# A change to a kernel

A Trainium2 kernel in raw Bass. Each change is traced through the code before it is run; then its result is given, and at the end why.

## The inputs

From the reference program:

~~~python
D_MODEL = 2048
BATCH = 1
SEQ = 256
DEPTH = 1
N_MIXERS = 3
PLE_DIM = 256
NORM_EPS = 1e-6
NEG_INF = -1e30
TINY = 1e-30
Q_BLOCK = 128
N_BUCKETS = 32
BUCKET_MAX_DIST = 2048
N_BIAS_HEADS = 16
LRU_WIDTH = D_MODEL
LRU_BLOCKS = 8
LRU_BLOCK_W = LRU_WIDTH // LRU_BLOCKS
CONV_W = 4
LRU_C = 8.0
DIL_PATTERNS = ((128, 1), (512, 4), (2048, 16))
N_DIL = len(DIL_PATTERNS)
DIL_HEADS = 16
DIL_HEAD_DIM = 64
DIL_WIDTH = DIL_HEADS * DIL_HEAD_DIM
DIL_IN_COLS = N_DIL * 3 * DIL_WIDTH + DIL_WIDTH
NSA_HEADS = 16
NSA_KV_GROUPS = 4
NSA_REP = NSA_HEADS // NSA_KV_GROUPS
NSA_HEAD_DIM = 128
NSA_WIDTH = NSA_HEADS * NSA_HEAD_DIM
NSA_KV_WIDTH = NSA_KV_GROUPS * NSA_HEAD_DIM
CMP_BLOCK = 32
CMP_STRIDE = 16
CMP_HIDDEN = 512
SEL_BLOCK = 64
SEL_TOPK = 16
WIN = 512
SEL_QCHUNK = 16
FORCE_BONUS = 1e4
NSA_SPLITS = (NSA_WIDTH,) + (NSA_KV_WIDTH,) * 6 + (3 * NSA_HEADS, NSA_WIDTH)
NSA_IN_COLS = sum(NSA_SPLITS)
CTX_LEN = 256
GRID_W = 64
D_CONV = D_MODEL // 2
CONV_WIDTH = 31
def setup_inputs(seed=0):
    out = dict(first_inputs(seed))
    for name, value in second_inputs(seed + 1).items():
        if name != "x":
            out[name + "_2"] = value
    return out
def setup_inputs(seed=0):
    import zlib
    import numpy as np
    out = dict(_drawn_inputs(seed))
    spreads = {}
    factors = {'a_b_r': 23.717,
     'a_b_i': 8.0,
     'ctx_2': 8.0,
     'c_ctx_2': 8.0,
     'b_mod_2': 2.765,
     'norm_pre_mix_2': 4.624,
     'norm_post_mix_2': 6.061,
     'norm_pre_mlp_2': 5.13,
     'norm_post_mlp_2': 6.042,
     'conv_dw_b_2': 42.97,
     'conv_ln_g_2': 52.377,
     'conv_ln_b_2': 200.0,
     'hgrn_lb_logits_2': 8.0,
     'hgrn_norm_g_2': 7.763}
    for name, (base, spread) in spreads.items():
        noise = np.random.default_rng([zlib.crc32(name.encode()), seed]).standard_normal(out[name].shape)
        drawn = base * np.exp(spread * noise) if base else spread * noise
        out[name] = jnp.asarray(drawn.astype(out[name].dtype))
    for name, factor in factors.items():
        out[name] = (out[name] * factor).astype(out[name].dtype)
    return out
~~~

## The kernel

This version passes the check below. Parts that the changes do not touch are left out, as marked.

~~~python
from contextlib import ExitStack
import numpy as np
import concourse.bass as bass
from concourse import mybir
F32 = mybir.dt.float32
FR = mybir.dt.float32r
U8 = mybir.dt.uint8
ALU = mybir.AluOpType
ACT = mybir.ActivationFunctionType
AX_X = mybir.AxisListType.X
P = 128
T = 256
D = 2048
KT = D // P
BLK = 1024
NF = 7
NB = 4
LA = 2
GBANKS = 4
KB = 256
PARAMS = [
    ("norm_pre", 16), ("norm_post", 16), ("conv_w", 64), ("conv_b", 16), ("b_r", 16), ("b_i", 16),
# ... lines 23 to 25 left out
PCOL = {}
# ... lines 27 to 30 left out
NPARAM = _at
NCONST = 128 + 4
STAT = {n: i + 1 for i, n in enumerate(
    ["x", "y1", "x2", "ctx", "cmean", "cvar", "ro0", "ro1", "ro2", "ro3", "y2", "x3", "out"])}
RECIP = {n: i + 1 for i, n in enumerate(n for n in STAT if n != "cmean")}
NORMED = {"ux": 0, "um": 1, "uc": 2, "u2": 3}
SQUARES = {"aout": 0, "pleg": 1, "wout": 2, "mlp2": 3}
PARTS_OF = {"small_params": 6, "recurrence": 16, "prepare_ctx": 26, "conv_branch": 46, "conv_split": 8,
            "ctx_decayed": 8, "ctx_states": 18, "hgrn": 27, "readout": 7}
HALVES = ("mlp1", "mlp2")
AFTER = {"xb": 2, "gate": 2, "pleg": 1, "cg": 1, "ff": 1, "fb": 1, "gc": 1, "gh": 2, "mlp1": 2}
def timetable():
    blocks, order, steps = [], [], []
    mods = [i for i in range(192) if i // 8 not in (0, 1, 2, 3, 20)]
    spread = [i for i in range(192) if i // 8 in (0, 2, 3)]
    paused = [False]
    def add(kind, name, index, los=(0, BLK), arg=None):
        order.append((kind, index if arg is None else arg))
        for lo in los:
            blocks.append({"of": "w", "name": name, "index": index, "lo": lo})
    def add_mod(n, until):
        for _ in range(n):
            if mods and mods[0] % 8 == 0 and not paused[0] and mods[0] > 64:
                paused[0] = True
                return
            paused[0] = False
            if mods and mods[0] < until:
                blocks.append({"of": "v", "name": "mod", "index": mods.pop(0), "lo": 0})
    def add_spread():
        if spread:
            i = spread.pop(0)
            blocks.append({"of": "p", "name": "mod", "index": i, "lo": 0, "fill": False, "first": i % 8 == 0,
                           "last": i % 8 == 7})
    def add_pair(kind, name, one, two, fill=(0, 0, 0), after=0):
        order.append((kind, (one, two)))
        cg, kp0, kp1 = fill
        ring = [{"of": "w", "name": name, "index": index, "lo": lo} for lo in (0, BLK) for index in (one, two)]
        ring[after:after] = [{"of": "p", "name": "mod", "index": 8 * cg + kp, "lo": 0, "fill": True,
                              "first": kp == kp0, "last": kp == kp1 - 1} for kp in range(kp0, kp1)]
        blocks.extend(ring)
    add_pair("xb", "a_in", 0, 1)
    for j in range(1, 8):
        for n in range(2):
            add("xb", "a_in", 2 * j + n)
            if j > 1 or n:
                add_spread()
        if j % 2 == 0:
            add("gates", "a_gates", j // 2 - 1)
    for j in range(16):
        add("gate", "a_in", 16 + j)
        if j == 1:
            add("gates", "a_gates", 3)
        add_spread()
        add_mod(int(j % 2 or j == 14), 64)
    for j in range(16):
        add("aout", "a_out", j)
        add_mod(1, 64)
    for j in range(4):
        add("plep", "ple_p", j, (0,))
    add_pair("pleg", "ple_g", 0, 1, (1, 0, 8), 4)
    for j in range(2, 16):
        add("pleg", "ple_g", j)
        add_mod(j % 2, 64)
    add_pair("cv", "w_in", 40, 41, (20, 0, 4), 2)
    for t in range(42, 56):
        add("cv" if t < 48 else "cg", "w_in", t)
        add_mod(int(t < 48), 160)
    for t in range(24):
        add("i" if t < 8 else "ff" if t < 16 else "fb", "w_in", t)
        add_mod(0 if t < 8 else 2 if t < 16 else 4, 160)
    for t in range(24, 32):
        add("q", "w_in", t)
    for t in range(32, 40):
# ... lines 104 to 114 left out
    for j in range(16):
        add("wout", "w_out", j)
        add_mod(((2, 2, 2, 1) * 3 + (2, 2, 1, 0))[j], 160)
    assert mods[0] >= 160
    for q in range(4):
        if q == 0:
            add_pair("mlp1", "mlp1", 0, 1, (20, 4, 8))
        for j in range(2 if q == 0 else 0, 16):
            add("mlp1", "mlp1", 16 * q + j)
        for j in range(16):
            add("mlp2", "mlp2", 4 * j + q, arg=(q, j))
            add_mod(1, 192)
    assert not mods and not spread
    count = {"w": 0, "v": 0, "p": 0}
# ... lines 129 to 133 left out
    st = {"issued": 0, "ready": 0, "at": 0, "bank": 0, "split": 0, "used": 0, "hold": 0, "prod": 0,
          "stride": 2, "since": 0, "open": None, "first_prod": []}
    used_at = []
    rows, chains, background, beside, calls, finished = [], [], [], [], {}, set()
    def next_bank():
        g = st["bank"] % GBANKS
        st["bank"] += 1
        uses[g] += 1
        return g, uses[g]
    def close():
        cg = st["open"]
        st["open"] = None
        n = 2 if cg < 8 else 1
        for v in range(n):
            closes.append((cg, v, *next_bank()))
        steps.append(("close", cg))
    def end_row():
        while rows:
            row_step()
    def row_step():
        cg, n, last = rows[0]
        rows[0][1] += 1
        if n == 0:
            rows_at.append((cg, last, any(r[0] == cg for r in rows_at)))
        if n != 1:
            steps.append(("row", len(rows_at) - 1, {0: 0, 2: 1, 3: 2}[n]))
        if n == 3:
            rows.pop(0)
# ... lines 162 to 178 left out
    def mods_done(lo, hi):
        if st["open"] is not None and lo <= st["open"] < hi:
            close()
        if any(lo <= r[0] < hi for r in rows):
            end_row()
    def load_ahead():
        while st["issued"] < min(st["ready"] + NF, len(blocks)):
            steps.append(("load", st["issued"]))
            st["issued"] += 1
    def prepare(fill=0, ahead=LA):
        while st["ready"] < len(blocks) and (st["split"] <= st["used"] + ahead or fill):
            i = st["ready"]
            b = blocks[i]
            if b["of"] == "w" and st["split"] > st["used"] + ahead:
                break
            if b["of"] == "p" and b["fill"]:
                if not fill:
                    break
                fill -= 1
            load_ahead()
            if b["of"] == "w":
                steps.append(("split", i, st["split"]))
                st["split"] += 1
            else:
                mod(i)
            st["ready"] += 1
        load_ahead()
# ... lines 206 to 219 left out
    def finish():
        while background or beside:
            step()
    def advance():
        for c in list(chains):
            c[2] += 1
            if 2 <= c[2] <= AFTER[c[0]] + 1:
                steps.append(("after", c[0], c[1], c[2] - 1))
            if c[2] == AFTER[c[0]] + 1:
                chains.remove(c)
    def settle():
        while chains:
            advance()
    def begin():
        prepare()
        advance()
        if rows and st["used"] >= st["hold"]:
            row_step()
        skip()
    def skip():
        while blocks[st["at"]]["of"] != "w":
            st["at"] += 1
    def end():
        used_at.append(st["prod"])
        st["at"] += 1
        st["used"] += 1
    def tick():
        st["since"] += 1
        if st["since"] >= st["stride"]:
            st["since"] = 0
            step()
    def product(what, n, first=True, last=True):
        at = len(steps)
        for k in range(n):
            steps.append(("prod", what, k, first and k == 0, last and k == n - 1, k == n - 1, st["used"]))
            if k + 1 < n:
                tick()
        st["prod"] += 1
        return at
    def new_tile(what):
        tile[what] = list(next_bank())
    def evac(what):
        tile[what].append(st["prod"])
        steps.append(("evac", what))
        if what[0] in AFTER:
            chains.append([what[0], what[1], 0])
    def linear(kind, j, halves=2):
        new_tile((kind, j))
        for h in range(halves):
            begin()
            product((kind, j, h), 8, first=h == 0, last=h == halves - 1)
            end()
            tick()
        evac((kind, j))
    def linear_pair(kind, js):
        for j in js:
            new_tile((kind, j))
        made = 0
        for h in range(2):
            while made < min(8 * h + 4, KT):
                steps.append(("make", kind, made))
                made += 1
            begin()
            for k in range(8):
                while made < min(8 * h + k + 5, KT):
                    steps.append(("make", kind, made))
                    made += 1
                for n, j in enumerate(js):
                    steps.append(("prod", (kind, j, h), k, h + k == 0, h == 1 and k == 7, k == 7, st["used"] + n))
            for n in range(2):
                st["prod"] += 1
                skip()
                end()
        for n, j in enumerate(js):
            tile[(kind, j)].append(st["prod"] - 1 + n)
            steps.append(("evac", (kind, j)))
            if kind in AFTER:
                chains.append([kind, j, 0])
        advance()
    steps.append(("start",))
    prepare(ahead=1)
    steps.append(("recip", "x"))
    seen = set()
    for kind, j in order:
        first = kind not in seen
        if kind == "pleg" and first:
            prepare(ahead=NB - 1)
        if first or (kind == "mlp2" and j[1] == 0):
            settle()
        seen.add(kind)
        pair = isinstance(j, tuple) and kind != "mlp2"
        if kind == "xb":
            if pair:
                linear_pair(kind, j)
                background.append(("small_params", 0))
            else:
                linear(kind, j)
            if j == 12:
                steps.append(("late",))
        elif kind == "gates":
# ... lines 320 to 342 left out
                product((kind, 4 * j + n, 0), 2)
                evac((kind, 4 * j + n))
            end()
            if first:
                steps.append(("stat", "y1"))
        elif kind == "pleg":
            if pair:
                prepare(fill=8)
                linear_pair(kind, j)
            else:
                linear(kind, j)
            if j == 5:
                steps.append(("load_ctx",))
            if j == 15:
                steps.append(("warm", 2))
        elif kind == "cv":
            if pair:
                mods_done(0, 8)
                steps.append(("gains", "mix"))
                prepare(fill=1, ahead=1)
                steps.append(("stat", "x2"))
                prepare(fill=3, ahead=1)
                linear_pair(kind, j)
                st["stride"] = 4
            else:
                linear(kind, j)
            if j == 42:
                steps.append(("keep",))
                background.append(("prepare_ctx", 0))
        elif kind == "cg":
            linear(kind, j - 48)
        elif kind == "i":
            if first:
# ... lines 376 to 398 left out
        elif kind in ("pw", "hout"):
# ... lines 400 to 402 left out
        elif kind in ("gc", "gh"):
# ... lines 404 to 407 left out
            if first:
                mods_done(8, 12)
                steps.append(("gains", "wout"))
                steps.append(("warm", 3))
            linear(kind, j)
        elif kind == "mlp1":
            if pair:
                steps.append(("stat", "y2"))
                prepare(fill=3)
                for k in range(4):
                    steps.append(("add_y2", k))
                    steps.append(("sum_x3", k))
                    if k == 0:
                        prepare(fill=1, ahead=-2)
                mods_done(12, 20)
                steps.append(("gains", "mlp"))
                prepare(ahead=NB - 1)
                steps.append(("recip", "x3"))
                linear_pair(kind, j)
            else:
                linear(kind, j)
        elif kind == "mlp2":
            if j == (3, 0):
                mods_done(20, 24)
                steps.append(("gains", "out"))
# ... lines 433 to 435 left out
    return {"steps": steps, "blocks": blocks, "tile": tile, "used": used_at, "closes": closes, "rows": rows_at}
class Once:
    def __init__(self, engine):
        self.engine, self.passed = engine, {}
    def wait_ge(self, sem, value):
        if self.passed.get(sem, 0) < value:
            self.passed[sem] = value
            self.engine.wait_ge(sem, value)
def program(nc, ins, out):
    with ExitStack() as ctx:
        build(nc, ctx, ins, out)
def build(nc, ctx, ins, out):
    plan = timetable()
    steps, blocks, tile, used = plan["steps"], plan["blocks"], plan["tile"], plan["used"]
    closes, rows = plan["closes"], plan["rows"]
    def sb(name, shape, dt):
        return ctx.enter_context(nc.sbuf_tensor(name, shape, dt))
    def sem(name):
        return ctx.enter_context(nc.semaphore(name))
    WF = sb("WF", [P, NF, BLK], F32)
    WH = sb("WH", [P, NB, BLK], FR)
    WL = sb("WL", [P, NB, BLK], FR)
    SR = sb("SR", [P, 64 * KB], FR)
    PR = sb("PR", [P, NPARAM], F32)
    CN = sb("CN", [P, NCONST], F32)
    MK = sb("MK", [P, 7, P], U8)
    ONES = sb("ONES", [P, P], F32)
    MOD = sb("MOD", [P, 96], F32)
    MODC = sb("MODC", [P, 32], F32)
    SM = sb("SM", [P, 384], F32)
    AR = sb("AR", [P, 89 * KB], F32)
    bank = [ctx.enter_context(nc.psum_tensor(f"bank{i}", [P, 512], F32)) for i in range(8)]
    DR = nc.dram_tensor("x_kept", (P, KT * T), F32, kind="Internal").ap()
# ... lines 469 to 472 left out
    w_hi, w_lo, prod, mod_v, mod_p = (sem(n) for n in ("w_hi", "w_lo", "prod", "mod_v", "mod_p"))
# ... lines 474 to 484 left out
    ps_hi, ps_lo, ds_x, ds_hi, ds_lo, x2 = (sem(n) for n in ("ps_hi", "ps_lo", "ds_x", "ds_hi", "ds_lo", "x2"))
# ... lines 486 to 497 left out
    def area(at, tiles, t=T):
        a = AR[:, int(at * KB):int(at * KB) + tiles * t]
        return a.rearrange("p (k t) -> p k t", t=t)
    def split_area(at, tiles):
        a = SR[:, int(at * KB):int(at * KB) + 2 * tiles * T]
        return a.rearrange("p (k h t) -> p k h t", h=2, t=T)
    def raw(ap):
        return ap.bitcast(F32)
    def par(name, i=0, n=1):
        return PR[:, PCOL[name] + i:PCOL[name] + i + n]
    tiny = [0]
    def small(n):
        tiny[0] += n
        assert tiny[0] <= 384
        return SM[:, tiny[0] - n:tiny[0]]
    def rs_b(rs, w):
        return bass.AP(tensor=rs.tensor, offset=rs.offset, ap=[rs.ap[0], [0, w], [1, T]])
    def flat(X):
        return X.rearrange("p k t -> p (k t)")
    def blocks_of(X, m):
        return X.rearrange("p (n two m) -> p n two m", two=2, m=m)
    def totals(Tt):
        return Tt.rearrange("p (n two) -> p n two", two=2)
    def spread(Tt, which, m):
        v = totals(Tt)[:, :, which]
        return bass.AP(tensor=v.tensor, offset=v.offset, ap=[v.ap[0], v.ap[1], [0, m]])
    def turned(X):
        return bass.AP(tensor=X.tensor, offset=X.offset + T - 1, ap=[X.ap[0], [-1, T]])
    def alternating(X, quad0, m, head):
        ap = [[2 * m, 64 // m], [512 + m, 2]]
        if m > 1:
            ap.append([1, m])
        return bass.AP(tensor=X.tensor, offset=X.offset + head * T + quad0 * P, ap=[X.ap[0]] + ap)
    ident, eps, zero_c = CN[:, 0:128], CN[:, 128:129], CN[:, 129:130]
    zeros = bass.AP(tensor=zero_c.tensor, offset=zero_c.offset, ap=[zero_c.ap[0], [0, T]])
    XT, CT, PT, BIG = area(0, 16), area(24, 16), area(56, 2), area(64, 16)
    MF = flat(area(64, 4))[:, 0:7 * P].rearrange("p (l t) -> p l t", t=P)
    MA = [AR[:, 87 * KB:89 * KB], AR[:, 62 * KB:64 * KB]]
    RW = AR[0:2, 80 * KB:82 * KB]
    SQ = [area(82, 1)[:, 0, :], area(83, 1)[:, 0, :]]
    ACC = area(84, 1)[:, 0, :]
    RSTD = [area(85, 1)[:, 0, :], area(86, 1)[:, 0, :]]
    RX = RC = RSTD[1]
    XPARTS = area(82, 4)
    UX, UC, UM, DS, PS = split_area(0, 16), split_area(32, 16), split_area(0, 16), split_area(0, 16), split_area(28, 2)
    XCf, XCs = area(32, 8), split_area(32, 8)
    RR, II, AA, T2 = area(40, 4), area(44, 4), area(48, 4), area(52, 4)
    H, GT, YS = area(16, 16), area(58, 4), split_area(32, 16)
    YO, PP = area(32, 16), area(64, 16)
# ... lines 547 to 549 left out
    CV, CO = area(66, 8), area(74, 8)
    KFc, KBc, WFc, WBc = area(66, 8), area(74, 8), area(32, 8), area(48, 8)
    CS, OH = split_area(32, 8), split_area(48, 8)
    Y1, YH, YS2, YO1, XT2 = area(66, 16), area(0, 16), split_area(32, 16), area(16, 16), area(32, 16)
    MID, YO2, MT, SQB = split_area(32, 16), area(48, 16), area(64, 4), area(0, 16)
    CXQ = area(48, 16)
    TK = [AR[:, 50 * KB:53 * KB], AR[:, 53 * KB:56 * KB]]
    KK, QQ, KD = AR[:, 40 * KB:44 * KB], AR[:, 44 * KB:48 * KB], AR[:, 48 * KB:50 * KB]
    SS, TT = AR[:, 50 * KB:54 * KB], AR[:, 54 * KB:58 * KB]
    XK = [AR[:, 84 * KB:86 * KB], KD]
# ... lines 560 to 573 left out
    def bank_of(what):
        return bank[tile[what][0]]
    def psum(what):
        return bank_of(what)[:, 0:T]
    def cross(what):
        return bank_of(what)[:, T:2 * T]
    def left(what):
        g, n, _ = tile[what]
        return free[g], n
    def full(what):
        return prod, tile[what][2]
    def sg_done(n):
        return sg_v, n + 1
    def freed(i):
        b = blocks[i]
        return {"w": w_lo, "v": mod_v, "p": mod_p}[b["of"]], b["n"]
    def mod_blocks(cg):
        return max(b["n"] for b in blocks if b["of"] == "v" and b["index"] // 8 == cg)
    def close_of(cg):
        return [(n, c) for n, c in enumerate(closes) if c[0] == cg]
    def idle(name):
        def parts(_):
            for _ in range(PARTS_OF[name]):
                yield
        return parts
    ST = {"x": (RX, T, D), "y1": (RSTD[0], T, D), "x2": (RSTD[0], T, D), "ctx": (RC, T, D), "cvar": (SQ[1], T, 1024),
# ... lines 600 to 602 left out
    NORM = {
# ... lines 604 to 608 left out
    MAKES = {"xb": "ux", "cv": "um", "mlp1": "u2"}
    def sync_program(sync):
# ... lines 611 to 613 left out
        for what, *a in steps:
# ... lines 615 to 619 left out
            elif what == "load":
                i = a[0]
                b = blocks[i]
                if i >= NF:
                    w.wait_ge(*freed(i - NF))
                sync.dma_start(WF[:, i % NF, :], ins[b["name"]][b["index"]][:, b["lo"]:b["lo"] + BLK]).then_inc(
                    landed[i % NF], 16)
            elif what == "late":
# ... lines 628 to 635 left out
            elif what == "keep":
                w.wait_ge(x2, 16)
                sync.dma_start(DR.rearrange("p (k t) -> p k t", t=T), XT).then_inc(s_keep, 16)
            elif what == "back":
# ... lines 640 to 649 left out
    def tensor_program(tensor):
        w = Once(tensor)
        def mm(o, l, r, start, stop):
            return tensor.matmul(o, l, r, start=start, stop=stop, skip_group_check=True)
        moving = {"xb": UX, "gate": UX, "aout": YS, "plep": PS, "pleg": DS, "cv": UX, "cg": UX, "i": UX, "ff": UX,
                  "fb": UX, "q": UX, "g": UX, "pw": CS, "gc": UX, "hout": OH, "gh": UX, "wout": YS2, "mlp1": UM,
                  "mlp2": MID}
        def both(X):
            return bass.AP(tensor=X.tensor, offset=X.offset, ap=[X.ap[0], [32 * KB, 2], [1, T]])
        def product(what, k, start, stop, inc, n):
            kind, j, h = what
            slot, kt, off = n % NB, 8 * h + k, k * P
            if kind != "gates":
                hi, lo = moving[kind][:, kt, 0, :], moving[kind][:, kt, 1, :]
            o = psum((kind, j))
            w.wait_ge(w_lo, n + 1)
            if start:
                g, uses, _ = tile[(kind, j)]
                w.wait_ge(free[g], uses - 1)
            if kind in ("xb", "gate"):
                w.wait_ge(n_lo, kt + 1)
            elif kind in ("cv", "cg", "q", "g", "gc", "gh"):
                w.wait_ge(n_lo, 16 + kt + 1)
            elif kind in ("i", "ff", "fb"):
                w.wait_ge(n_lo, 32 + kt + 1)
                o, hi, lo = bank_of((kind, j))[:, :], both(hi), both(lo)
            elif kind == "mlp1":
                w.wait_ge(n_lo, 48 + kt + 1)
            elif kind == "gates":
                g, b, ri, m = j
                f = 4 * g + 2 * b + k
                hi, lo, off = XCs[:, f % 8, 0, :], XCs[:, f % 8, 1, :], (ri * 2 + k) * T + m * P
                w.wait_ge(xc_lo, f + 1)
            elif kind == "aout":
                w.wait_ge(ys_lo, kt + 1)
            elif kind == "plep":
                off = k * 512 + (j % 4) * P
                w.wait_ge(ps_lo, k + 1)
            elif kind == "pleg":
                w.wait_ge(ds_lo, kt // 2 + 1)
            elif kind == "pw":
                w.wait_ge(cs_lo, kt + 1)
            elif kind == "hout":
                w.wait_ge(oh_lo, kt + 1)
            elif kind == "wout":
                w.wait_ge(ys2_lo, kt + 1)
            elif kind == "mlp2":
                w.wait_ge(mid_lo, 16 * j[0] + kt + 1)
            wh, wl = WH[:, slot, off:off + P], WL[:, slot, off:off + P]
            if kind in HALVES:
                mm(bank_of((kind, j))[:, :], wh, flat(moving[kind][:, kt, :, :]), start, False)
                last = mm(cross((kind, j)), wl, hi, False, stop)
            else:
                mm(o, wh, hi, start, False)
                mm(o, wh, lo, False, False)
                last = mm(o, wl, hi, False, stop)
            if inc:
                last.then_inc(prod, 1)
        def stat(name):
            n = STAT[name]
# ... lines 710 to 722 left out
            elif name[:2] == "ro":
                w.wait_ge(ro_a, int(name[2]) + 1)
                i = mm(bank[7][:, :], ONES[:, :], ST[name][0], True, True)
            else:
# ... lines 727 to 732 left out
        def x3_part(k):
            w.wait_ge(st_sq, STAT["y2"])
            w.wait_ge(x3_sq, k + 1)
            for n in range(4):
                i = mm(bank[7][:, 0:T], ONES[:, :], SQB[:, 4 * k + n, :], k + n == 0, k == 3 and n == 3)
            if k == 3:
                i.then_inc(st_mm, 1)
# ... lines 740 to 752 left out
        def row(n):
            w.wait_ge(s_par, 32)
            w.wait_ge(row_a, n + 1)
            w.wait_ge(row_v, n)
            for x in range(4):
                i = tensor.transpose(bank[5][:, 2 * x:2 * x + 2], RW[:, x * P:x * P + P], ident[0:2, 0:2])
            i.then_inc(row_t, 1)
        def close(cg):
            for n, (_, v, g, uses) in close_of(cg):
                w.wait_ge(s_par, 32)
                w.wait_ge(free[g], uses - 1)
                w.wait_ge(mod_v, mod_blocks(cg))
                for x in range(4):
                    i = tensor.transpose(bank[g][:, x * P:x * P + P], MA[v][:, x * P:x * P + P], ident)
                i.then_inc(close_t, 1)
        def prepare_ctx(_):
            for _ in range(9):
                yield
            stat("ctx")
            for _ in range(17):
                yield
        def conv_branch(_):
            for _ in range(39):
                yield
            stat("cmean")
            for _ in range(4):
                yield
            stat("cvar")
            for _ in range(3):
                yield
# ... lines 783 to 862 left out
        def readout(pr):
            for _ in range(3):
                yield
            stat(f"ro{pr}")
            for _ in range(4):
                yield
# ... lines 869 to 888 left out
    def scalar_program(scalar):
        w = Once(scalar)
        own = [0]
        def act(o, x, f, scale=1.0, bias=0.0):
            if f == ACT.Copy:
                return scalar.activation(o, x, f, scale=scale)
            return scalar.activation(o, x, f, scale=scale, bias=bias)
        def mark(i):
            i.then_inc(a_own, 1)
            own[0] += 1
            return own[0]
        def split(i, k):
            w.wait_ge(landed[i % NF], 16 * (i // NF + 1))
            if k >= NB:
                w.wait_ge(prod, used[k - NB])
            act(WH[:, k % NB, :], WF[:, i % NF, :], ACT.Copy).then_inc(w_hi, 1)
        def root(name):
            dst, cols, n = ST[name]
            w.wait_ge(st_mm, STAT[name])
            w.wait_ge(s_par, 32)
            act(dst, bank[7][:, 0:cols], ACT.Sqrt, scale=1.0 / n, bias=eps).then_inc(st_sq, 1)
        def normed(name, k):
            S, _, _, sh, _, tmp, _ = NORM[name]
            w.wait_ge(n_t, 16 * NORMED[name] + k + 1)
            t = tmp[:, k % 3, :]
            if sh is None:
                act(S[:, k, 0, :], t, ACT.Copy).then_inc(n_hi, 1)
            else:
                act(S[:, k, 0, :], t, ACT.Identity, bias=sh(k)).then_inc(n_hi, 1)
        def make(kind, k):
# ... lines 919 to 926 left out
            if kind == "cv":
                w.wait_ge(*full(("pleg", 15)))
            if kind == "mlp1":
                w.wait_ge(*full(("gh", 15)))
# ... lines 931 to 945 left out
        def evac(what):
# ... lines 947 to 949 left out
            if kind == "xb":
                w.wait_ge(s_par, 32)
                w.wait_ge(xc_lo, j - 7)
                w.wait_ge(h_done, 4 * (j // 4 - 1))
                act(XCf[:, j % 8, :], ps, ACT.Identity, scale=par("conv_w", 48 + j), bias=par("conv_b", j)).then_inc(
                    cv_a, 1)
            elif kind == "gates":
# ... lines 957 to 959 left out
                act((RR if ri == 0 else II)[:, ft % 4, :], ps, ACT.Sigmoid,
                    bias=par("b_r" if ri == 0 else "b_i", ft)).then_inc(leave, 1)
            elif kind == "gate":
                w.wait_ge(ys_lo, j - 1)
                act(GT[:, 2 + j % 2, :], ps, ACT.Sigmoid).then_inc(ga, 1)
            elif kind in ("aout", "wout"):
                w.wait_ge(h_done, 16)
# ... lines 967 to 970 left out
                if kind == "aout":
                    act(YO[:, j, :], ps, ACT.Copy, scale=par("norm_post", j)).then_inc(leave, 1)
                else:
                    act(YO1[:, j, :], ps, ACT.Copy, scale=gga[:, j:j + 1]).then_inc(leave, 1)
            elif kind == "plep":
                w.wait_ge(mk_ok, 1)
                act(PP[:, j, :], ps, ACT.Copy).then_inc(leave, 1)
            elif kind == "pleg":
                w.wait_ge(x2, j - 1)
                act(area(58 + j % 2, 1)[:, 0, :], ps, ACT.Sigmoid).then_inc(leave, 1)
            elif kind == "cv":
                w.wait_ge(x2, 16)
                act(CV[:, j - 40, :], ps, ACT.Copy).then_inc(leave, 1)
            elif kind in ("cg", "gc"):
                n = j + (8 if kind == "gc" else 0)
                if kind == "cg":
                    w.wait_ge(acc, 28)
                w.wait_ge(*sg_done(n - 2))
                act(SQ[n % 2], ps, ACT.Sigmoid).then_inc(leave, 1)
            elif kind == "i":
                if j == 0:
# ... lines 992 to 994 left out
                act(Vx[:, j, :], bank_of(what)[:, 0:T], ACT.Copy)
                act(Vc[:, j, :], bank_of(what)[:, T:2 * T], ACT.Copy).then_inc(leave, 1)
            elif kind in ("ff", "fb"):
                X, C = (Fx, Fc) if kind == "ff" else (Bx, Bc)
                act(X[:, j, :], bank_of(what)[:, 0:T], ACT.Sigmoid)
                act(C[:, j, :], bank_of(what)[:, T:2 * T], ACT.Sigmoid).then_inc(leave, 1)
            elif kind in ("q", "g"):
                if kind == "g":
                    w.wait_ge(k_ok, 2)
                act((Qx if kind == "q" else Gx)[:, j, :], ps, ACT.Sigmoid).then_inc(sg_a, 1)
            elif kind == "pw":
                w.wait_ge(ctx_c, 8)
                act(Y1[:, j, :], ps, ACT.Copy).then_inc(leave, 1)
            elif kind == "hout":
                w.wait_ge(oh_lo, 8)
                act(YH[:, j, :], ps, ACT.Copy).then_inc(leave, 1)
            elif kind == "gh":
                if j < 2:
                    w.wait_ge(*sg_done(23))
                w.wait_ge(ys2_v, j - 1)
                act(SQ[j % 2], ps, ACT.Sigmoid).then_inc(leave, 1)
            elif kind == "mlp1":
                if j < 2:
# ... lines 1018 to 1020 left out
            elif kind == "mlp2":
                q, t = j
                y = YO2[:, t, :]
                if q == 0:
                    act(y, ps, ACT.Copy).then_inc(y2_a, 1)
                if q == 3:
                    w.wait_ge(*left(what))
# ... lines 1028 to 1054 left out
        def row(n):
            w.wait_ge(mod_p, rows[n][1])
            w.wait_ge(row_t, n)
            if n == len(rows) - 1:
                w.wait_ge(ys2_lo, 16)
            elif n == len(rows) - 2:
                w.wait_ge(x2, 16)
            act(RW, bank[6][0:2, :], ACT.Copy).then_inc(row_a, 1)
        def small_params(_):
            w.wait_ge(sp_v, 1)
            act(el, al, ACT.Exp, scale=-1.0).then_inc(sp_a, 1)
            for _ in range(4):
                yield
            w.wait_ge(sp_v, 2)
            act(le, le, ACT.Exp).then_inc(sp_a, 1)
            yield
            yield
# ... lines 1072 to 1121 left out
        def conv_split(_):
            for _ in range(4):
                yield
            w.wait_ge(co_ok, 1)
            w.wait_ge(*full(("fb", 7)))
            for t in range(8):
                act(CS[:, t, 0, :], CO[:, t, :], ACT.Copy).then_inc(cs_hi, 1)
                if t % 2:
                    yield
# ... lines 1131 to 1229 left out
    def vector_program(vector):
# ... lines 1231 to 1233 left out
        def tt(o, a, b, op):
            return vector.tensor_tensor(o, a, b, op)
        def ts(o, a, s1, s2, op1, op2=None):
            return vector.tensor_scalar(o, a, s1, s2, op1, op2) if op2 is not None else vector.tensor_scalar(
                o, a, s1, s2, op1)
        def stt(o, a, s, b, op1, op2):
            return vector.scalar_tensor_tensor(o, a, s, b, op1, op2)
        def mark(i):
            i.then_inc(v_own, 1)
            own[0] += 1
            return own[0]
        def marked():
            w.wait_ge(v_own, own[0])
        def split(i, k):
            w.wait_ge(w_hi, k + 1)
            tt(WL[:, k % NB, :], WF[:, i % NF, :], raw(WH[:, k % NB, :]), ALU.subtract).then_inc(w_lo, 1)
# ... lines 1250 to 1272 left out
        def close(cg):
            for n, (_, v, g, uses) in close_of(cg):
                w.wait_ge(close_t, n + 1)
                dst = (MOD if v == 0 else MODC)[:, 4 * cg:4 * cg + 4]
                vector.tensor_reduce(dst, bank[g][:, :].rearrange("p (x k) -> p x k", k=P), AX_X, ALU.add).then_inc(
                    free[g], 1)
                w.wait_ge(free[g], uses)
                added[cg] = mark(tt(dst, dst, par("b_mod", 4 * cg, 4), ALU.add))
        def row(n):
            cg, _, more = rows[n]
            w.wait_ge(row_t, n + 1)
            if more:
                w.wait_ge(row_v, n)
            cols = bank[5][:, 0:8].rearrange("p (x v) -> p x v", v=2)
            for v in range(2 if cg < 8 else 1):
                dst = (MOD if v == 0 else MODC)[:, 4 * cg:4 * cg + 4]
                i = tt(dst, cols[:, :, v], dst if more else par("b_mod", 4 * cg, 4), ALU.add)
            i.then_inc(row_v, 1)
        def mods_in(lo, hi):
            w.wait_ge(row_v, max((n + 1 for n, r in enumerate(rows) if lo <= r[0] < hi), default=0))
            w.wait_ge(v_own, max((at for cg, at in added.items() if lo <= cg < hi), default=0))
# ... lines 1294 to 1307 left out
        def inverse(name):
            dst = ST[name][0]
            w.wait_ge(st_sq, STAT[name])
            vector.reciprocal(dst, dst).then_inc(st_rs, 1)
# ... lines 1312 to 1314 left out
            def low(k):
                t = tmp[:, k % 3, :]
                w.wait_ge(n_hi, at + k + 1)
                if sh is None:
                    tt(S[:, k, 1, :], t, raw(S[:, k, 0, :]), ALU.subtract).then_inc(n_lo, 1)
                else:
                    stt(S[:, k, 1, :], t, sh(k), raw(S[:, k, 0, :]), ALU.add, ALU.subtract).then_inc(n_lo, 1)
# ... lines 1322 to 1334 left out
        def make(kind, k):
            if kind != "pleg":
                normed(MAKES[kind], k)
            elif k % 2 == 0:
                w.wait_ge(st_rs, RECIP["y1"])
                w.wait_ge(*left(("aout", 15)))
                mark(tt(YO[:, k:k + 2, :], YO[:, k:k + 2, :], rs_b(RSTD[0], 2), ALU.mult))
                marked()
                tt(XT[:, k:k + 2, :], XT[:, k:k + 2, :], YO[:, k:k + 2, :], ALU.add).then_inc(ds_x, 1)
                w.wait_ge(ds_hi, k // 2 + 1)
                tt(DS[:, k:k + 2, 1, :], XT[:, k:k + 2, :], raw(DS[:, k:k + 2, 0, :]), ALU.subtract).then_inc(ds_lo, 1)
        def evac(what):
            kind, j = what
            ps, leave = psum(what), left(what)[0]
            if kind == "xb":
                xc = XCf[:, j % 8, :]
                w.wait_ge(cv_a, j + 1)
                for tap in (2, 1, 0):
                    s = 3 - tap
                    if tap < 2:
                        marked()
                    i = stt(xc[:, s:], ps[:, 0:T - s], par("conv_w", tap * 16 + j), xc[:, s:], ALU.mult, ALU.add)
                    if tap:
                        mark(i)
                    else:
                        i.then_inc(leave, 1)
            elif kind == "gate":
                w.wait_ge(ga, j + 1)
                w.wait_ge(h_done, j + 1)
                tt(GT[:, j % 2, :], ps, H[:, j, :], ALU.mult).then_inc(leave, 1)
            elif kind in ("q", "g"):
                s = (Qx if kind == "q" else Gx)[:, j, :]
                w.wait_ge(sg_a, j + 1 + (8 if kind == "g" else 0))
                stt(s, ps, float(P) ** -0.5 if kind == "q" else 1.0, s, ALU.mult, ALU.mult).then_inc(leave, 1)
            elif kind == "mlp2":
                q, t = j
                y = YO2[:, t, :]
                w.wait_ge(*full(what))
                if q == 0:
                    w.wait_ge(y2_a, t + 1)
                else:
                    w.wait_ge(*left(("mlp2", (q - 1, t))))
                    mark(tt(y, y, ps, ALU.add))
                    marked()
                tt(y, y, cross(what), ALU.add).then_inc(leave, 1)
        def after(kind, j, n):
            if kind == "xb" and n == 2:
                w.wait_ge(xc_hi, j + 1)
                tt(XCs[:, j % 8, 1, :], XCf[:, j % 8, :], raw(XCs[:, j % 8, 0, :]), ALU.subtract).then_inc(xc_lo, 1)
            elif kind == "gate" and n == 1:
                w.wait_ge(*left((kind, j)))
                tt(GT[:, j % 2, :], GT[:, j % 2, :], GT[:, 2 + j % 2, :], ALU.mult).then_inc(gz, 1)
            elif kind == "gate":
                w.wait_ge(ys_hi, j + 1)
                tt(YS[:, j, 1, :], GT[:, j % 2, :], raw(YS[:, j, 0, :]), ALU.subtract).then_inc(ys_lo, 1)
            elif kind == "pleg":
                s = area(58 + j % 2, 1)[:, 0, :]
                w.wait_ge(*left((kind, j)))
                mark(tt(s, s, PP[:, j, :], ALU.mult))
                marked()
                w.wait_ge(ds_x, 8)
                tt(XT[:, j, :], XT[:, j, :], s, ALU.add).then_inc(x2, 1)
            elif kind == "cg":
                w.wait_ge(*left((kind, j)))
# ... lines 1399 to 1472 left out
            def inputs(k):
                w.wait_ge(dec, 4 * g + k + 1)
                tt(II[:, k, :], II[:, k, :], XCf[:, 4 * (g % 2) + k, :], ALU.mult)
                return stt(RR[:, k, :], T2[:, k, :], 1.0, RR[:, k, :], ALU.add, ALU.mult)
# ... lines 1477 to 1562 left out
        def conv_split(_):
            for _ in range(4):
                yield
            for t in range(8):
                w.wait_ge(cs_hi, t + 1)
                tt(CS[:, t, 1, :], CO[:, t, :], raw(CS[:, t, 0, :]), ALU.subtract).then_inc(cs_lo, 1)
                if t % 2:
                    yield
# ... lines 1571 to 1725 left out
    def pool_program(pool):
        w = Once(pool)
        pool.memset(ONES[:, :], 1.0).then_inc(ones_ok, 1)
        for group in range(4):
            for ft in range(1, 15):
                w.wait_ge(sq, 16 * group + ft + 1)
                w.wait_ge(acc, 14 * group + ft - 1)
                pool.tensor_tensor(ACC, ACC, SQ[ft % 2], ALU.add).then_inc(acc, 1)
# ... lines 1734 to 1739 left out
def masks():
    s = np.arange(P)[:, None]
    t = np.arange(P)[None, :]
    return np.stack([((s // (2 << l) == t // (2 << l)) & (s // (1 << l) != t // (1 << l))).astype(np.float32)
                     for l in range(7)], axis=1)
def kernel(**inputs):
# ... lines 1746 to 1748 left out
    def feat(x):
        return x.reshape(-1, P).T
    def tokens(x):
        return np.ascontiguousarray(x.T.reshape(-1, P, T).transpose(1, 0, 2).reshape(P, -1))
    def tiles(w, cols):
        k, n = w.shape
        return np.ascontiguousarray(
            w.reshape(k // P, P, n // cols, cols).transpose(2, 1, 0, 3).reshape(n // cols, P, -1))
    vec = {
        "norm_pre": a["norm_pre"][0], "norm_post": a["norm_post"][0], "conv_w": a["a_conv_w"][0].reshape(-1),
        "conv_b": a["a_conv_b"][0], "b_r": a["a_b_r"][0].reshape(-1), "b_i": a["a_b_i"][0].reshape(-1),
        "lam": a["a_lam"][0], "c": a["c_2"][0], "cc": a["c_ctx_2"], "b_mod": a["b_mod_2"][0],
        "npm": a["norm_pre_mix_2"][0], "nqm": a["norm_post_mix_2"][0], "npl": a["norm_pre_mlp_2"][0],
        "nql": a["norm_post_mlp_2"][0], "dw_w": a["conv_dw_w_2"][0].reshape(-1), "dw_b": a["conv_dw_b_2"][0],
        "ln_g": a["conv_ln_g_2"][0], "ln_b": a["conv_ln_b_2"][0], "lb": a["hgrn_lb_logits_2"].reshape(-1),
# ... lines 1764 to 1767 left out
    consts[:, P] = 1e-6
    wr = np.stack([a["a_w_r"][0], a["a_w_i"][0]]).reshape(2, 4, 2, 2, P, T)
    arrays = {
        "xT": tokens(a["x"][0]), "ctxT": tokens(a["ctx_2"][0]), "pT": tokens(a["p"][0, 0]),
        "params": np.ascontiguousarray(np.concatenate([feat(vec[n]) for n, _ in PARAMS], axis=1)),
        "consts": consts, "masks": np.ascontiguousarray(masks()),
        "a_in": tiles(a["a_w_in"][0], P),
        "a_gates": np.ascontiguousarray(wr.transpose(1, 4, 2, 0, 3, 5).reshape(4, P, 2048)),
        "a_out": tiles(a["a_w_out"][0], P),
        "ple_g": tiles(a["ple_w_gate"][0], P),
        "ple_p": tiles(a["ple_w_proj"][0], 512),
        "mod": np.ascontiguousarray(
            a["w_mod_2"][0].reshape(8, 2, P, 24, 512).transpose(3, 0, 2, 1, 4).reshape(192, P, BLK)),
        "w_in": tiles(a["w_in_2"][0], P),
        "pw": tiles(a["conv_pw_w_2"][0], P),
        "hout": tiles(a["hgrn_out_w_2"][0], P),
        "w_out": tiles(a["w_out_2"][0], P),
        "mlp1": tiles(a["mlp_w1_2"][0], P),
        "mlp2": np.ascontiguousarray(
            a["mlp_w2_2"][0].reshape(4, 16, P, 16, P).transpose(3, 0, 2, 1, 4).reshape(64, P, 2048)),
    }
    nc = _bacc.Bacc("TRN2", target_bir_lowering=False, num_devices=1, dynamic_dma_scratch_size=1024)
    args = {}
    for n, v in arrays.items():
        args[n] = nc.dram_tensor(f"in_{n}", v.shape, mybir.dt.from_np(v.dtype), kind="ExternalInput").ap()
    out = nc.dram_tensor("out_0", (P, KT * T), F32, kind="ExternalOutput").ap()
# ... lines 1794 to 1798 left out
~~~

## The check

Each version is built for the chip and then run in the instruction-level simulator with its race detector on. The run must end, and the outputs must be finite and agree with the reference within bounds. A version can fail by a data race, a semaphore race, a deadlock, NaN or inf, wrong values, a read of memory that it has not written, or a refusal by the build. The simulator fills memory that was never written with NaN and refuses most reads of bytes that still belong to an earlier tile.

## Change 1, to the kernel above

~~~diff
--- before.py
+++ after.py
@@ -61,18 +61,19 @@
             i = spread.pop(0)
             blocks.append({"of": "p", "name": "mod", "index": i, "lo": 0, "fill": False, "first": i % 8 == 0,
                            "last": i % 8 == 7})
-    def add_pair(kind, name, one, two, fill=(0, 0, 0), after=0):
-        order.append((kind, (one, two)))
+    def add_quad(kind, name, one, fill=(0, 0, 0), after=0):
+        order.append((kind, tuple(range(one, one + 4))))
         cg, kp0, kp1 = fill
-        ring = [{"of": "w", "name": name, "index": index, "lo": lo} for lo in (0, BLK) for index in (one, two)]
+        ring = [{"of": "w", "name": name, "index": one + b // 2, "lo": b % 2 * BLK} for b in range(8)]
         ring[after:after] = [{"of": "p", "name": "mod", "index": 8 * cg + kp, "lo": 0, "fill": True,
                               "first": kp == kp0, "last": kp == kp1 - 1} for kp in range(kp0, kp1)]
         blocks.extend(ring)
-    add_pair("xb", "a_in", 0, 1)
-    for j in range(1, 8):
+    add_quad("xb", "a_in", 0)
+    for j in range(2, 8):
         for n in range(2):
             add("xb", "a_in", 2 * j + n)
-            if j > 1 or n:
+            add_spread()
+            if j == 2:
                 add_spread()
         if j % 2 == 0:
             add("gates", "a_gates", j // 2 - 1)
@@ -87,14 +88,14 @@
         add_mod(1, 64)
     for j in range(4):
         add("plep", "ple_p", j, (0,))
-    add_pair("pleg", "ple_g", 0, 1, (1, 0, 8), 4)
-    for j in range(2, 16):
+    add_quad("pleg", "ple_g", 0, (1, 0, 8), 3)
+    for j in range(4, 16):
         add("pleg", "ple_g", j)
-        add_mod(j % 2, 64)
-    add_pair("cv", "w_in", 40, 41, (20, 0, 4), 2)
-    for t in range(42, 56):
+        add_mod(j % 2 + int(j == 4), 64)
+    add_quad("cv", "w_in", 40, (20, 0, 4), 2)
+    for t in range(44, 56):
         add("cv" if t < 48 else "cg", "w_in", t)
-        add_mod(int(t < 48), 160)
+        add_mod((1 + t % 2) * int(t < 48), 160)
     for t in range(24):
         add("i" if t < 8 else "ff" if t < 16 else "fb", "w_in", t)
         add_mod(0 if t < 8 else 2 if t < 16 else 4, 160)
@@ -118,8 +119,8 @@
     assert mods[0] >= 160
     for q in range(4):
         if q == 0:
-            add_pair("mlp1", "mlp1", 0, 1, (20, 4, 8))
-        for j in range(2 if q == 0 else 0, 16):
+            add_quad("mlp1", "mlp1", 0, (20, 4, 8), 2)
+        for j in range(4 if q == 0 else 0, 16):
             add("mlp1", "mlp1", 16 * q + j)
         for j in range(16):
             add("mlp2", "mlp2", 4 * j + q, arg=(q, j))
@@ -251,7 +252,10 @@
     def product(what, n, first=True, last=True):
         at = len(steps)
         for k in range(n):
-            steps.append(("prod", what, k, first and k == 0, last and k == n - 1, k == n - 1, st["used"]))
+            kind, j, h = what
+            off = k * 512 + j % 4 * P if kind == "plep" else (j[2] * 2 + k) * T + j[3] * P if kind == "gates" else k * P
+            steps.append(("prod", (kind, j), 8 * h + k, off, first and k == 0, last and k == n - 1, k == n - 1,
+                          st["used"]))
             if k + 1 < n:
                 tick()
         st["prod"] += 1
@@ -271,30 +275,27 @@
             end()
             tick()
         evac((kind, j))
-    def linear_pair(kind, js):
+    def linear_quad(kind, js):
         for j in js:
             new_tile((kind, j))
         made = 0
-        for h in range(2):
-            while made < min(8 * h + 4, KT):
+        for b in range(8):
+            while made < min(2 * b + 2, KT):
                 steps.append(("make", kind, made))
                 made += 1
             begin()
-            for k in range(8):
-                while made < min(8 * h + k + 5, KT):
-                    steps.append(("make", kind, made))
-                    made += 1
+            while made < min(2 * b + 4, KT):
+                steps.append(("make", kind, made))
+                made += 1
+            for kk in range(2):
                 for n, j in enumerate(js):
-                    steps.append(("prod", (kind, j, h), k, h + k == 0, h == 1 and k == 7, k == 7, st["used"] + n))
-            for n in range(2):
-                st["prod"] += 1
-                skip()
-                end()
-        for n, j in enumerate(js):
-            tile[(kind, j)].append(st["prod"] - 1 + n)
-            steps.append(("evac", (kind, j)))
-            if kind in AFTER:
-                chains.append([kind, j, 0])
+                    kt = 2 * b + kk
+                    steps.append(("prod", (kind, j), kt, (4 * kk + n) * P, kt == 0, kt == KT - 1, 4 * kk + n == 7,
+                                  st["used"]))
+            st["prod"] += 1
+            end()
+        for j in js:
+            evac((kind, j))
         advance()
     steps.append(("start",))
     prepare(ahead=1)
@@ -307,10 +308,10 @@
         if first or (kind == "mlp2" and j[1] == 0):
             settle()
         seen.add(kind)
-        pair = isinstance(j, tuple) and kind != "mlp2"
+        quad = isinstance(j, tuple) and kind != "mlp2"
         if kind == "xb":
-            if pair:
-                linear_pair(kind, j)
+            if quad:
+                linear_quad(kind, j)
                 background.append(("small_params", 0))
             else:
                 linear(kind, j)
@@ -346,9 +347,9 @@
             if first:
                 steps.append(("stat", "y1"))
         elif kind == "pleg":
-            if pair:
+            if quad:
                 prepare(fill=8)
-                linear_pair(kind, j)
+                linear_quad(kind, j)
             else:
                 linear(kind, j)
             if j == 5:
@@ -356,17 +357,17 @@
             if j == 15:
                 steps.append(("warm", 2))
         elif kind == "cv":
-            if pair:
+            if quad:
                 mods_done(0, 8)
                 steps.append(("gains", "mix"))
                 prepare(fill=1, ahead=1)
                 steps.append(("stat", "x2"))
                 prepare(fill=3, ahead=1)
-                linear_pair(kind, j)
+                linear_quad(kind, j)
                 st["stride"] = 4
             else:
                 linear(kind, j)
-            if j == 42:
+            if quad:
                 steps.append(("keep",))
                 background.append(("prepare_ctx", 0))
         elif kind == "cg":
@@ -411,7 +412,7 @@
                 steps.append(("warm", 3))
             linear(kind, j)
         elif kind == "mlp1":
-            if pair:
+            if quad:
                 steps.append(("stat", "y2"))
                 prepare(fill=3)
                 for k in range(4):
@@ -423,7 +424,7 @@
                 steps.append(("gains", "mlp"))
                 prepare(ahead=NB - 1)
                 steps.append(("recip", "x3"))
-                linear_pair(kind, j)
+                linear_quad(kind, j)
             else:
                 linear(kind, j)
         elif kind == "mlp2":
@@ -656,9 +657,9 @@
                   "mlp2": MID}
         def both(X):
             return bass.AP(tensor=X.tensor, offset=X.offset, ap=[X.ap[0], [32 * KB, 2], [1, T]])
-        def product(what, k, start, stop, inc, n):
-            kind, j, h = what
-            slot, kt, off = n % NB, 8 * h + k, k * P
+        def product(what, kt, off, start, stop, inc, n):
+            kind, j = what
+            slot = n % NB
             if kind != "gates":
                 hi, lo = moving[kind][:, kt, 0, :], moving[kind][:, kt, 1, :]
             o = psum((kind, j))
@@ -677,14 +678,13 @@
                 w.wait_ge(n_lo, 48 + kt + 1)
             elif kind == "gates":
                 g, b, ri, m = j
-                f = 4 * g + 2 * b + k
-                hi, lo, off = XCs[:, f % 8, 0, :], XCs[:, f % 8, 1, :], (ri * 2 + k) * T + m * P
+                f = 4 * g + 2 * b + kt
+                hi, lo = XCs[:, f % 8, 0, :], XCs[:, f % 8, 1, :]
                 w.wait_ge(xc_lo, f + 1)
             elif kind == "aout":
                 w.wait_ge(ys_lo, kt + 1)
             elif kind == "plep":
-                off = k * 512 + (j % 4) * P
-                w.wait_ge(ps_lo, k + 1)
+                w.wait_ge(ps_lo, kt + 1)
             elif kind == "pleg":
                 w.wait_ge(ds_lo, kt // 2 + 1)
             elif kind == "pw":
@@ -1754,6 +1754,9 @@
         k, n = w.shape
         return np.ascontiguousarray(
             w.reshape(k // P, P, n // cols, cols).transpose(2, 1, 0, 3).reshape(n // cols, P, -1))
+    def beside(w, one):
+        four = w[one:one + 4].reshape(4, P, 4, 2, 2, P).transpose(2, 1, 3, 4, 0, 5).reshape(4, P, 2048)
+        return np.concatenate([w[:one], four, w[one + 4:]])
     vec = {
         "norm_pre": a["norm_pre"][0], "norm_post": a["norm_post"][0], "conv_w": a["a_conv_w"][0].reshape(-1),
         "conv_b": a["a_conv_b"][0], "b_r": a["a_b_r"][0].reshape(-1), "b_i": a["a_b_i"][0].reshape(-1),
@@ -1771,18 +1774,18 @@
         "xT": tokens(a["x"][0]), "ctxT": tokens(a["ctx_2"][0]), "pT": tokens(a["p"][0, 0]),
         "params": np.ascontiguousarray(np.concatenate([feat(vec[n]) for n, _ in PARAMS], axis=1)),
         "consts": consts, "masks": np.ascontiguousarray(masks()),
-        "a_in": tiles(a["a_w_in"][0], P),
+        "a_in": beside(tiles(a["a_w_in"][0], P), 0),
         "a_gates": np.ascontiguousarray(wr.transpose(1, 4, 2, 0, 3, 5).reshape(4, P, 2048)),
         "a_out": tiles(a["a_w_out"][0], P),
-        "ple_g": tiles(a["ple_w_gate"][0], P),
+        "ple_g": beside(tiles(a["ple_w_gate"][0], P), 0),
         "ple_p": tiles(a["ple_w_proj"][0], 512),
         "mod": np.ascontiguousarray(
             a["w_mod_2"][0].reshape(8, 2, P, 24, 512).transpose(3, 0, 2, 1, 4).reshape(192, P, BLK)),
-        "w_in": tiles(a["w_in_2"][0], P),
+        "w_in": beside(tiles(a["w_in_2"][0], P), 40),
         "pw": tiles(a["conv_pw_w_2"][0], P),
         "hout": tiles(a["hgrn_out_w_2"][0], P),
         "w_out": tiles(a["w_out_2"][0], P),
-        "mlp1": tiles(a["mlp_w1_2"][0], P),
+        "mlp1": beside(tiles(a["mlp_w1_2"][0], P), 0),
         "mlp2": np.ascontiguousarray(
             a["mlp_w2_2"][0].reshape(4, 16, P, 16, P).transpose(3, 0, 2, 1, 4).reshape(64, P, 2048)),
     }
~~~

### Trace

1. Hunks in order.
 - `add_quad`: eight ring blocks, index `one + b // 2`, `lo = b % 2 * BLK`, fill blocks inserted at `after`.
 - xb: a quad for a_in 0..3, then j from 2, and two spread blocks after each tile of j==2.
 - pleg: quad 0..3, fill after 3, an extra v block at j==4. cv: quad 40..43, v blocks shifted. mlp1: quad 0..3, fill now after 2 instead of 0.
 - `product` steps now carry (kind, j), kt and a byte-column offset `off`.
 - `linear_quad`: four tiles in banks 0..3, eight blocks, one prod increment per block, four evacs, one `advance()`.
 - Callers pair to quad; "keep" moves behind the quad.
 - tensor `product` takes kt and off.
 - `beside` repacks the weights of a_in, ple_g, w_in and mlp1.

2. Repacking. A row has 2048 = 4*2*2*128 columns, so kt = 4a+2b+c. `transpose(2, 1, 3, 4, 0, 5)` gives (a, P, b, c, tile, col). Block B = 2a+b is read as `index one + B // 2`, `lo = B % 2 * BLK`. Inside it tile n of half c sits at (4c+n)*128. The step uses `kt = 2 * b + kk` and `(4 * kk + n) * P`. For B=0, c=0, n=3: kt 0, offset 384; for B=3, c=1, n=0: kt 7, offset 512; for B=7, c=1, n=3: kt 15, offset 896. They agree, and w_in's `one` is 40 on both sides.

3. Offsets of plep and gates: `k * 512 + j % 4 * P` and `(j[2] * 2 + k) * T + j[3] * P` equal the deleted expressions. With h=0, kt is k, so `ps_lo, kt + 1` and `f = 4 * g + 2 * b + kt` are unchanged.

4. PSUM flags and slots. Start is `kt == 0` once per tile, each tile in its own bank, so no start clears another group. The increment at `4 * kk + n == 7` is on the last matmul of the block; TensorE matmuls complete in program order (the Trainium skill, TensorE page), so a weight slot is released correctly. `evac` appends `st["prod"]` after all eight, which covers every tile's last matmul.

5. Do four tiles leave a bank for a `close` inside the quad? A v block would have to be prepared there. At b=7, used = base+7 and splits run through base+9, which are the two w blocks of the next tile; `split = base+10 > used + 2` stops the loop. The v block after that tile is not reached, and the fill blocks use the row path in bank 6. No close lands inside.

6. Fill order. cv: two w blocks are split at used = u-1, then `prepare(fill=1, ahead=1)` and `prepare(fill=3, ahead=1)` take the four p blocks. mlp1: two w blocks split ahead, three fills, one fill with `ahead=-2`, then `prepare(ahead=NB - 1)` splits u+2 and u+3. pleg: three w blocks split, then eight fills by `prepare(fill=8)`. The counts close.

7. xb spread. At the first begin after the quad, used=8 and split=10, so two p blocks enter before `small_params` has taken a step. Can that block? ACT and DVE reach its six parts within twelve ticks of xb tile 4, before a split that needs tile 4's product (split 12 waits on `used[8]`, emitted at used=10). The PE wait is in left-out `mod_product`, so nothing is claimed beyond that: no cycle follows from the printed lines.

8. The xb quad's evacs. ACT waits `xc_lo, j - 7` and `h_done, 4 * (j // 4 - 1)`, both not positive for j=0..3. DVE waits `cv_a, j + 1`. All four pass, and the `after` steps follow at later begins.

9. The pleg quad's evacs. `for j in js: evac((kind, j))` puts evac 0, 1, 2, 3 on ACT back to back. ACT runs `w.wait_ge(x2, j - 1)` before writing `area(58 + j % 2, 1)`:
 - j=0: x2 >= -1; j=1: x2 >= 0; both pass.
 - j=2: x2 >= 1; j=3: x2 >= 2.
 The printed increment of x2 is in DVE's `after`, kind "pleg": `tt(XT[:, j, :], XT[:, j, :], s, ALU.add).then_inc(x2, 1)`. Where is `after(pleg, 0, 1)` placed?

10. `evac` appends chains `[pleg, j, 0]`. The quad's final `advance()` raises them to 1, and `2 <= c[2]` fails, so no step is emitted. The next order item is pleg 4, not first, so no `settle()`. `linear` calls `begin()`, which is `prepare()` and only then `advance()`. The `after` steps for 0..3 therefore follow whatever `prepare` emits.

11. What does that `prepare` emit? used = base+8, split = base+10, and `split <= used + 2` holds. At most the v block behind pleg 4 comes first, which leaves split alone. Next is pleg 5's first w block, not beyond used+2, so `("split", i, base+10)` is emitted. A split is run by ACT, `act(WH...).then_inc(w_hi, 1)`, and by DVE, `w.wait_ge(w_hi, k + 1)`, here w_hi >= base+11.

12. Streams by hand:
 - ACT: evac 0, evac 1, evac 2 (needs x2 >= 1), evac 3, split base+10 (increments w_hi).
 - DVE: split base+10 (needs w_hi >= base+11), then after(pleg, 0) (increments x2).
 ACT needs DVE's `after`, DVE stands before it in split, and that split needs ACT's later split. Both queues are strict FIFO (PSUM page of the Trainium skill), so neither can pass its waiting instruction. The cycle does not depend on timing.

13. Could something break the cycle? `Once` only drops waits already passed, and x2 >= 1 was never passed on ACT: evac 0 and 1 ask for -1 and 0. Could the pair form have had it? There evac 0 and 1 stood alone and evac 2 came after the begin that issued after(pleg, 0). With two staging tiles, areas 58 and 59, the quad is the first to ask for four. PE then stops too once it needs w_lo for base+10.

14. Remaining places. The cv quad's `w.wait_ge(x2, 16)` asks for increments issued by the earlier `settle()`, so it adds no cycle. For mlp1 the lines behind `if j < 2` are left out. "keep" waits x2 >= 16 and reads XT as before.

15. Forecast: weights, offsets, flags and banks of the quad hold, and xb should run through. The pleg quad then stops on every schedule, ACT at evac of tile 2 on x2 and DVE at the split on w_hi. That is a deadlock, met before any later place.

Verdict before the run: it deadlocks (chance of passing: 3 in 100).

### Result

The version deadlocked.

~~~text
DeadlockException: Deadlock detected!
simulate(): machine quiescent with 13 timeline(s) still parked — deadlock:
  Core 0: DVE waits for ACT, ACT waits for DVE.
  Core 0: DVE is stuck at I-20962 (TensorTensor, kernel.py:1235): w_hi (Sem118) is 118 and must be >= 119. ACT I-17634 (Activation, kernel.py:894) would add 1, but comes 2 instructions after I-17630, where ACT is stuck; 517 more instructions would add to it.
  Core 0: ACT is stuck at I-17630 (Activation, kernel.py:895): x2 (Sem164) is 0 and must be >= 1. DVE I-20967 (TensorTensor, kernel.py:1235) would add 1, but comes 3 instructions after I-20962, where DVE is stuck; 15 more instructions would add to it.
  Core 0: PE is stuck at I-5006 (Eve
~~~

## Trying a fix

Step 12 found it. ACT I-17630 is the evac of tile 2, at x2 0 for 1. DVE I-20962 is its split, at w_hi 118 for 119, ahead of I-20967. PE's line is cut. The repair must place the pleg `after` steps between the quad's evacs.

~~~diff
--- before.py
+++ after.py
@@ -296,4 +296,7 @@
             end()
         for j in js:
+            if j != js[0]:
+                advance()
+                advance()
             evac((kind, j))
         advance()
~~~

Two `advance()` calls between evacs repeat the cadence of `linear`, so DVE adds to x2 for tiles 0 and 1 before evac 2 and evac 3 and ahead of the next split. xb and mlp1 get that order too, with no split between. Likely safe, though the mlp1 evac and the later `prepare_ctx` rest on left-out lines, and the deadlock hid every place behind pleg: a second fault is possible. Chance of passing: 77 in 100.

The patched version passed the check.

The run confirms that the reported deadlock is gone and that nothing behind "pleg" fails the check; the patched version was not run on a chip. The patch cures the cycle and keeps the quads. It over-orders: one `advance()` per gap would serve "pleg", and xb ran through without any. What the added calls do for mlp1 was not tested alone, and its waits stand in left-out lines. "The repair must place" is false: by the printed lines, one more `advance()` after the last evac would be enough for the "pleg" cycle. It would put the pleg `after` steps ahead of the next split on DVE, where they add to x2 while ACT waits at evac 2; ACT's `after` is left out, and this form was not run.

## Why change 1 failed

The deciding rule is from the Trainium skill (PSUM page): ScalarE and VectorE queues are strict FIFO, so the order in which the steps are emitted decides. Before the change, the pair evacuated only tiles 0 and 1 before a `begin()`, and `linear` runs two `begin()` calls between evacs. Each `after` was thus issued before the evac that reuses its staging area. A chip would hang too (not run).

The trace in hindsight. Steps 9 to 12 decided it, and they hold; base recounts to 32 (xb) + 8 (gates) + 32 (gate) + 32 (aout) + 4 (plep) = 108. Step 1 has one wrong word: `off` is no byte offset, since `WH[:, slot, off:off + P]` counts it in elements; the sums of steps 2 and 3 use it rightly. The result settles the doubt of step 7, which rested partly on left-out `mod_product`, since xb ran through. Step 14 left mlp1's waits open because they are not printed. The patched version spaces those evacs as well, and no run shows whether they needed it. Step 13's PE stop at base+10 is unconfirmed, because the message is cut off there.

To carry over. When a change groups more tiles before their deferred follow-up steps, compare the group size with the number of staging buffers that the evacuation wait allows. Then list both in-order engine streams from the first evacuation that must wait for a follow-up to the step that emits this follow-up.
